# A change to a kernel

A Trainium2 kernel in Tile. Each change is traced through the code before it is run; then its result is given, and at the end why.

## The inputs

From the reference program:

~~~python
D_MODEL = 1024
BATCH = 1
SEQ = 256
DEPTH = 2
DEC_BATCH = 8
DEC_SEQ = 1
PAST_LEN = 1024
PAGE_SIZE = 128
F32 = jnp.float32
RET_HEADS = 4
RET_DK = 128
RET_DV = 128
RET_CHUNK = 128
ROPE_BASE = 10000.0
SSD_HEADS = 16
SSD_HEAD_DIM = 64
SSD_GROUPS = 2
SSD_STATE = 128
SSD_CONV = 4
SSD_CHUNK = 128
SSD_INNER = SSD_HEADS * SSD_HEAD_DIM
SSD_CONV_DIM = SSD_INNER + 2 * SSD_GROUPS * SSD_STATE
SWA_Q_HEADS = 8
SWA_KV_HEADS = 2
SWA_HEAD_DIM = 64
WINDOW = 128
SWA_QBLK = 128
N_BUCKETS = 32
BUCKET_MAX_DIST = 128
D_FF = ((8 * D_MODEL // 3 + 255) // 256) * 256
ALPHA = (2 * DEPTH) ** 0.25
BETA = (8 * DEPTH) ** -0.25
EPS = 1e-5
IN_SIZES = (RET_HEADS * RET_DK, RET_HEADS * RET_DK, RET_HEADS * RET_DV, RET_HEADS * RET_DV,
            SSD_INNER, SSD_CONV_DIM, SSD_HEADS,
            SWA_Q_HEADS * SWA_HEAD_DIM, SWA_KV_HEADS * SWA_HEAD_DIM, SWA_KV_HEADS * SWA_HEAD_DIM,
            3 * D_MODEL)
N_IN = sum(IN_SIZES)
~~~

The reference program's inputs, by name, type and shape:

~~~text
x_prompt: float32 [1, 256, 1024]
x_sample: float32 [8, 1, 1024]
state_ret: float32 [2, 8, 4, 128, 128]
state_ssm: float32 [2, 8, 16, 64, 128]
state_conv: float32 [2, 8, 3, 1536]
cache_swa_k: float32 [2, 8, 128, 2, 64]
cache_swa_v: float32 [2, 8, 128, 2, 64]
w_in: float32 [2, 1024, 8464]
conv_w: float32 [2, 4, 1536]
conv_b: float32 [2, 1536]
dt_bias: float32 [2, 16]
a_log: float32 [2, 16]
d_skip: float32 [2, 16]
ssd_norm_w: float32 [2, 1024]
sinks: float32 [2, 8]
rel_bias: float32 [32, 8]
w_br_ret: float32 [2, 512, 1024]
w_br_ssd: float32 [2, 1024, 1024]
w_br_swa: float32 [2, 512, 1024]
w_out: float32 [2, 1024, 1024]
ln1_g: float32 [2, 1024]
ln1_b: float32 [2, 1024]
ln2_g: float32 [2, 1024]
ln2_b: float32 [2, 1024]
w_ffn_gate: float32 [2, 1024, 2816]
w_ffn_up: float32 [2, 1024, 2816]
w_ffn_down: float32 [2, 2816, 1024]
~~~

## The kernel

This version passes the check below. Parts that the changes do not touch are left out, as marked.

~~~python
import math
from contextlib import ExitStack, nullcontext
import numpy as np
import concourse.bass as bass
import concourse.tile as tile
from concourse import mybir
from concourse._compat import with_exitstack
F32 = mybir.dt.float32
F32R = mybir.dt.float32r
AF = mybir.ActivationFunctionType
ALU = mybir.AluOpType
AX = mybir.AxisListType
PSUM = bass.MemoryType.PSUM
DRAM = bass.MemoryType.DRAM
D = 1024
DEPTH = 2
SEQ = 256
NS = 8
T = SEQ + NS
KB = D // 128
N_IN = 8464
D_FF = 2816
KF = D_FF // 128
ALPHA = (2 * DEPTH) ** 0.25
EPS = 1e-5
PAST = 1024
NEG = -1e30
RSCALE = 128**-0.5
CONV = 1536
QR, KR, VR, GR, ZZ, XBC, DT, QC, KC, GATE = 0, 512, 1024, 1536, 2048, 3072, 4608, 4624, 5136, 5392
def _bucket(dist):
    n, mx = 32, 128
    e = n // 2
    df = np.maximum(dist, 1).astype(np.float32)
    large = e + (np.log(df / np.float32(e)) / np.float32(math.log(mx / e)) * np.float32(n - e)).astype(np.int32)
    return np.where(dist < e, dist, np.minimum(large, n - 1))
def _constants():
    secs = {}
    p = np.arange(128)
    secs["ident"] = np.eye(128)
    secs["ones"] = np.ones((128, 128))
    half = 64
    inv = (10000.0 ** (-np.arange(half) / half)).astype(np.float32)
# ... lines 44 to 79 left out
    off, cols, at = {}, [], 0
# ... lines 81 to 87 left out
_CST, _OFF = _constants()
LOG_GAMMA = [math.log(1.0 - 2.0 ** (-5.0 - h)) for h in range(4)]
class Kern:
    def __init__(self, ctx, tc, a):
        self.ctx, self.tc, self.nc, self.a = ctx, tc, tc.nc, a
        self.last, self.after, self.credit = {}, (), 0
        E = ctx.enter_context
        self.cp = E(tc.tile_pool(name="cp", bufs=1))
        self.xp = E(tc.tile_pool(name="xp", bufs=1))
        self.wp = E(tc.tile_pool(name="wp", bufs=4))
        self.wps, self.nstrip = [self.wp], 0
        self.hp = E(tc.tile_pool(name="hp", bufs=3))
        self.hps, self.nsplit = [self.hp], 0
        self.gp = E(tc.tile_pool(name="gp", bufs=4))
        self.psg = E(tc.tile_pool(name="psg", bufs=4, space=PSUM))
        self.psm = E(tc.tile_pool(name="psm", bufs=4, space=PSUM))
        self.dp = E(tc.tile_pool(name="dp", bufs=2, space=DRAM))
    def mm(self, out, lhsT, rhs, start=True, stop=True):
        return self.nc.tensor.matmul(out, lhsT, rhs, start=start, stop=stop).ins
    def tr(self, out, in_):
        k = in_.shape[0]
        self.nc.tensor.transpose(out, in_, self.c("ident")[:k, :k])
    def c(self, name):
        at, n = _OFF[name]
        return self.cst[:, at : at + n]
    def act(self, out, in_, func=AF.Copy, bias=None, scale=1.0, accum=None):
        kw = {}
        if bias is not None:
            kw["bias"] = bias
        if accum is not None:
            kw["accum_out"] = accum
        i = self.nc.scalar.activation(out=out, in_=in_, func=func, scale=scale, **kw)
        self.last[func] = i.ins
        return i.ins
    def tt(self, out, a, b, op):
        return self.nc.vector.tensor_tensor(out=out, in0=a, in1=b, op=op).ins
    def mul(self, out, a, b):
        self.tt(out, a, b, ALU.mult)
    def add(self, out, a, b):
        self.tt(out, a, b, ALU.add)
    def sub(self, out, a, b):
        self.tt(out, a, b, ALU.subtract)
    def stt(self, out, a, s, b, op0, op1):
        return self.nc.vector.scalar_tensor_tensor(out=out, in0=a, scalar=s, in1=b, op0=op0, op1=op1).ins
    def ts(self, out, a, s1, op0, s2=None, op1=None):
        kw = {"op1": op1} if op1 is not None else {}
        self.nc.vector.tensor_scalar(out=out, in0=a, scalar1=s1, scalar2=s2, op0=op0, **kw)
    def dma(self, out, in_):
        return self.nc.gpsimd.dma_start(out, in_).ins
    def ld(self, out, in_):
        self.nc.sync.dma_start(out, in_)
    def pm(self, name):
        return self.psm.tile([128, 512], F32, tag="m", name=name)
    def pg(self, name):
        return self.psg.tile([128, 512], F32, tag="g", name=name)
    def strip(self, pieces, shape, name):
        pool = self.wps[self.nstrip % len(self.wps)]
        self.nstrip += 1
        t = pool.tile([128, 2048], F32, tag="w", bufs=4 if pool is self.wp else 2, name=name)
# ... lines 147 to 158 left out
    def wsplit(self, raw, shape):
        n = int(np.prod(shape))
        pool = self.hps[self.nsplit % len(self.hps)]
        self.nsplit += 1
        h, l = (pool.tile([128, 1024], F32R, tag=t, bufs=3 if pool is self.hp else 1, name=t) for t in ("wh", "wl"))
        spec = {2: "p (a b) -> p a b", 3: "p (a b c) -> p a b c"}[len(shape)]
        kw = dict(zip("abc", shape))
        kw.pop("abc"[len(shape) - 1])
        hv, lv = h[:, :n].rearrange(spec, **kw), l[:, :n].rearrange(spec, **kw)
        hf = h[:, :n].bitcast(F32).rearrange(spec, **kw)
        with self.tc.high_priority(200):
            self.act(hv, raw)
            self.sub(lv, raw, hf)
        if len(shape) == 3:
            hv = h[:, :n].rearrange("p (a b) -> p a b", a=shape[0])
            lv = l[:, :n].rearrange("p (a b) -> p a b", a=shape[0])
        return hv, lv
    def mm3(self, ps, wh, wl, xh, xl, first, last):
        self.mm(ps, wh, xh, first, False)
        self.mm(ps, wh, xl, False, False)
        self.mm(ps, wl, xh, False, last)
    def xsplit(self, h, l, src):
        self.act(h, src)
        self.sub(l, src, h.bitcast(F32))
    def gemm(self, w, x, ps, first=True, last=True):
        wh, wl = w
        n = len(x)
        for k in range(n):
            self.mm3(ps, wh[:, k], wl[:, k], x[k][0], x[k][1], first and k == 0, last and k == n - 1)
    def gemm_kouter(self, ws, x, pss):
        n = len(x)
        for k in range(n):
            for (wh, wl), ps in zip(ws, pss):
                self.mm3(ps, wh[:, k], wl[:, k], x[k][0], x[k][1], k == 0, k == n - 1)
    def load_x(self):
        nc, a, cp = self.nc, self.a, self.cp
        keep = _OFF["onehot"][0]
        self.cst = cp.tile([128, keep], F32, name="cst")
        nc.sync.dma_start(self.cst[:, 0:128], a["cst"][:, 0:128])
        self.xb = [self.xp.tile([128, KB, T + 2], F32R, name=f"x{c}") for c in "hl"]
        self.xw = [tuple(t[:, k] for t in self.xb) for k in range(KB)]
        self.x = [(h[:, :T], lo[:, :T]) for h, lo in self.xw]
        xt = [self.T4("xt")[:, :D] for _ in range(2)]
        xs = self.T4("xts")[:NS, :D]
        nc.sync.dma_start(xt[0], a["x_prompt"][0, 0:128])
        nc.sync.dma_start(xt[1], a["x_prompt"][0, 128:256])
        nc.sync.dma_start(xs, a["x_sample"][:, 0])
        bias = self.bias_table()
        next(bias)
        self.queue.append(bias)
        for k in range(KB):
            if k == KB - 1:
                self.pump(1)
            ps = self.pm("ps_x")
            for c in range(2):
                self.tr(ps[:, c * 128 : (c + 1) * 128], xt[c][:, k * 128 : (k + 1) * 128])
            self.tr(ps[:, SEQ:T], xs[:, k * 128 : (k + 1) * 128])
            self.xsplit(*self.x[k], ps[:, :T])
        self.eps = cp.tile([128, 2], F32, name="eps")
        self.neg = cp.tile([128, 128], F32R, name="neg")
        self.alpha = [cp.tile([128, 128], F32R, name=f"al{c}") for c in "hl"]
        h, lo = self.alpha
        self.act(h, self.c("ident"), scale=ALPHA)
        self.stt(lo, self.c("ident"), ALPHA, h.bitcast(F32), ALU.mult, ALU.subtract)
        nc.vector.memset(self.neg.bitcast(F32), -1.0 / 128)
        nc.vector.memset(self.eps[:, 0:1], EPS)
        nc.vector.memset(self.eps[:, 1:2], 4.0 * EPS)
    def load_const(self):
        nc, a = self.nc, self.a
        keep = _OFF["onehot"][0]
        nc.sync.dma_start(self.cst[:, 128:], a["cst"][:, 128:keep])
        self.par = [None] * DEPTH
    def params(self, l):
        nc, a, cp = self.nc, self.a, self.cp
        rows = self.T2("par_rows")[:100, :128]
        q = nc.sync.dma_start
        q(rows[0:48], a["conv_w"][l].rearrange("t (b c) -> (t b) c", c=128))
        q(rows[48:60], a["conv_b"][l].rearrange("(b c) -> b c", c=128))
        for n, nm in enumerate(("ln1_g", "ln1_b", "ln2_g", "ln2_b", "ssd_norm_w")):
            q(rows[60 + 8 * n : 68 + 8 * n], a[nm][l].rearrange("(b c) -> b c", c=128))
        ps = self.pm("ps_par")
        self.tr(ps[:, :100], rows)
        t = cp.tile([128, 100], F32, name=f"par{l}")
        self.act(t[:, :60], ps[:, :60], scale=0.5)
        self.act(t[:, 60:], ps[:, 60:100])
        hd = cp.tile([128, 16 + 16 + 8 + 8], F32, name=f"head{l}")
        q(hd[:, 0:16], a["dt_bias"][l].partition_broadcast(128))
        q(hd[:, 16:32], a["a_log"][l].partition_broadcast(128))
        for s in range(2):
            q(
                hd[s * 64 : s * 64 + 64, 32:40],
                a["d_skip"][l].rearrange("(h s) -> s h", s=2)[s].partition_broadcast(64),
            )
        q(hd[:, 40:48], a["sinks"][l].partition_broadcast(128))
        self.act(hd[:, 16:32], hd[:, 16:32], AF.Exp)
        self.par[l] = (t, hd)
    def bias_table(self):
        nc, a = self.nc, self.a
        keep = _OFF["onehot"][0]
        cs0 = self.T2("cs0")[:, : _CST.shape[1] - keep]
        nc.sync.dma_start(cs0, a["cst"][:, keep:])
        oh, sel = cs0[:32, 0:129], cs0[:8, 129:257]
        rb = self.S([32, 8], "rb")
        nc.sync.dma_start(rb, a["rel_bias"])
        row = self.T2("brow")[:8, :385]
        nc.gpsimd.memset(row[:, :383], NEG)
        nc.sync.dma_start(row[:, 383:385], a["sinks"].rearrange("l h -> h l"))
        yield
        ps = self.pm("ps_rb")
        self.mm(ps[:8, :129], rb, oh)
        nc.vector.tensor_copy(out=row[:, 127:256], in_=ps[:8, :129])
        self.bias_s = self.cp.tile([128, 131], F32, name="bias_s")
        ps = self.pm("ps_bs")
        self.mm(ps[:, :129], sel, row[:, 127:256])
        self.mm(ps[:, 129:131], sel, row[:, 383:385])
        self.act(self.bias_s, ps[:, :131])
        self.bias = self.dp.tile([8, 128, 383], F32, name="bias")
        self.ld(self.bias, row[:, :383].unsqueeze(1).to_broadcast([8, 128, 383]))
        yield
    def ln_start(self, l, which):
        self.lnp = self.par[l][0], 60 + 16 * which
        par, g0 = self.lnp
        gb = par[:, g0 : g0 + 16].rearrange("p (b k) -> p k b", b=2)
        h, lo = (t[:, :, T : T + 2] for t in self.xb)
        self.nc.vector.tensor_copy(out=h, in_=gb)
        self.sub(lo, gb, h.bitcast(F32))
        with self.tc.issue_after(self.last[AF.Tanh]):
            self.act(self.rs[:, 0:1], self.eps[:, 0:1], AF.Sqrt)
    def residual(self, m, ps, sums, final=False):
        z, (h, lo) = self.z, self.x[m]
        par, g0 = self.lnp
        if final and m == KB - 1:
            self.sq7 = self.gp.tile([128, T], F32, tag="t", name="sq")
            self.act(z[m], ps)
            self.act(self.sq7, z[m], AF.Square)
            self.add(self.s1, self.s1, z[m])
            self.act(z[m], z[m], AF.Copy, scale=par[:, g0 + m : g0 + m + 1])
            self.pvar = self.pm("ps_var")
            self.by_token(self.pvar, sums, self.c("ones")[:, 0:1], stop=False)
            return
        self.stt(z[m], h.bitcast(F32), ALPHA, ps, ALU.mult, ALU.add)
        self.stt(z[m], lo.bitcast(F32), ALPHA, z[m], ALU.mult, ALU.add)
        if m == 0:
            self.z0 = self.gp.tile([128, T], F32R, tag="z0", bufs=1, name="z0")
            self.act(self.z0, z[0])
            pc = self.pm("ps_c")
            self.shift(pc[:, :T], True)
            self.add(z[0], z[0], pc[:, :T])
            if final:
                self.s1 = self.gp.tile([128, T], F32, tag="s1", bufs=1, name="s1")
                self.act(self.s1, z[0])
        elif m == 1:
            if not final:
                self.s1 = self.gp.tile([128, T], F32, tag="s1", bufs=1, name="s1")
            self.add(self.s1, self.s1 if final else z[0], z[1])
        else:
            self.add(self.s1, self.s1, z[m])
        if sums is not None:
            sq = sums if m == 0 else self.gp.tile([128, T], F32, tag="t", name="sq")
            self.act(sq, z[m], AF.Square)
            if m:
                self.add(sums, sums, sq)
        else:
            if m == 0:
                self.pvar = self.pm("ps_var")
            sq = self.gp.tile([128, T], F32, tag="t", name="sq")
            self.act(sq, z[m], AF.Square)
            self.mm(self.pvar[:, :T], self.c("ones"), sq, m == 0, m == KB - 1)
        g = par[:, g0 + m : g0 + m + 1]
        if final:
            self.act(z[m], z[m], AF.Copy, scale=g)
        else:
            self.act(h, z[m], AF.Copy, scale=g)
            self.stt(lo, z[m], g, h.bitcast(F32), ALU.mult, ALU.subtract)
    def shift(self, ps, first=False):
        self.mm(ps, self.neg, self.z0, first, True)
    def ln_stats(self, sums=None):
        gp = self.gp
        if sums is not None:
            self.pvar = self.pm("ps_var")
            self.mm(self.pvar[:, :T], self.c("ones"), sums)
        ps = self.pm("ps_mu")
        self.mu_mm = self.mm(ps[:, :T], self.c("ones"), self.s1)
        nmu = self.nmu = gp.tile([128, T], F32, tag="s1", bufs=1, name="nmu")
        r = self.rstd = gp.tile([128, T], F32, tag="z0", bufs=1, name="rstd")
        v = self.pvar[:, :T]
        self.act(r, ps[:, :T], AF.Square, scale=1.0 / D)
        self.act(nmu, ps[:, :T], scale=-1.0 / D)
        self.stt(v, v, 1.0 / D, r, ALU.mult, ALU.subtract)
        self.rsqrt(r, v, 1.0, 0)
        with self.tc.issue_after(self.last[AF.Sqrt]):
            self.act(self.rs[:, 0:1], self.eps[:, 0:1], AF.Tanh)
    def ln_finish(self):
        par, g0 = self.lnp
        for k0 in range(0, KB, 2):
            zb = self.zt[:, k0 * T : (k0 + 2) * T].rearrange("p (k t) -> p k t", k=2)
            self.add(zb, zb, self.nmu.unsqueeze(1).to_broadcast([128, 2, T]))
            split = k0 in (6,)
            if split:
                self.mul(zb, zb, self.rstd.unsqueeze(1).to_broadcast([128, 2, T]))
            for k in (k0, k0 + 1):
                z, (h, lo) = self.z[k], self.x[k]
                g, b = (par[:, o + k : o + k + 1] for o in (g0, g0 + 8))
                if split:
                    self.act(h, z, AF.Identity, bias=b, scale=g)
                    i = self.act(z, z, AF.Identity, bias=b, scale=g)
                else:
                    self.stt(z, z, g, self.rstd, ALU.mult, ALU.mult)
                    i = self.act(h, z, AF.Identity, bias=b)
                    j = self.stt(lo, z, b, h.bitcast(F32), ALU.add, ALU.subtract)
            if split:
                h, lo = (t[:, k0 : k0 + 2, :T] for t in self.xb)
                j = self.tt(lo, zb, h.bitcast(F32), ALU.subtract)
        self.normed = i, j
    def unnormed(self, w, after=True):
        ps = self.pg("ps_z")
        with self.tc.issue_after(self.mu_mm) if after else nullcontext():
            self.gemm(w, self.xw, ps[:, : T + 2])
        wc = self.gp.tile([128, 2], F32, tag="wc", bufs=4, name="wc")
        v = self.gp.tile([128, T], F32, tag="t", name="v")
        self.act(wc, ps[:, T : T + 2])
        self.stt(v, self.nmu, wc[:, 0:1], ps[:, :T], ALU.mult, ALU.add)
        self.mul(v, v, self.rstd)
        self.act(v, v, AF.Identity, bias=wc[:, 1:2])
        return v
    def rsqrt(self, out, v, scale, eps):
        self.act(out, v, AF.Sqrt, bias=self.eps[:, eps : eps + 1], scale=scale)
        self.nc.vector.reciprocal(out=out, in_=out)
    def pump(self, n):
        self.credit = self.credit % 1 + n
        while self.credit >= 1 and self.queue:
            g = self.queue[0]
            try:
                with ExitStack() as es:
                    for i in self.after:
                        es.enter_context(self.tc.issue_after(i))
                    next(g)
            except StopIteration:
                self.queue.pop(0)
            self.credit -= 1
    def drain(self, g):
        while g in self.queue:
            self.pump(1)
    def layer(self, l):
        a, tc = self.a, self.tc
        self.rs = self.gp.tile([128, 8], F32, tag="rs", bufs=1, name="rs")
        self.queue = []
        with ExitStack() as es:
            self.mx = es.enter_context(tc.tile_pool(name=f"mx_{l}", bufs=1, reuse_waits="tile"))
            self.st = self.mx
            self.mixers(l)
        with ExitStack() as es:
            self.fp = es.enter_context(tc.tile_pool(name=f"fp_{l}", bufs=1, reuse_waits="tile"))
            self.st = self.fp
            self.hps, self.nsplit = [self.hp] * 3 + [self.fp] * 1, 0
            self.ffn(l)
            self.hps, self.nsplit = [self.hp], 0
    def slot(self, tag, cols, bufs, name, dt=F32):
        return self.mx.tile([128, cols], dt, tag=tag, bufs=bufs, name=name)
    def E8(self, name):
        return self.xp.tile([128, 8 * T], F32, tag="e8", bufs=2, name=name)
    def E4(self, name):
        return self.slot("e4", 4 * T, 3, name)
    def E2(self, name):
        return self.slot("e2", 2 * T, 1, name)
    def E1(self, name):
        return self.slot("e1", T, 4, name)
    def T8(self, name, dt=F32):
        return self.slot("t8", 8 * T, 3, name, dt)
    def T4(self, name):
        return self.slot("t4", 4 * T, 3, name)
    def T2(self, name):
        return self.slot("t2", 2 * T, 6, name)
    def T1(self, name):
        return self.slot("t1", T, 4, name)
    def ST(self, name):
        return self.slot("stg", 512, 2, name)
    def SI(self, name):
        return self.st.tile([128, 4 * T], F32, tag="in", bufs=2, name=name)
    def SO(self, name):
        return self.st.tile([128, 4 * T], F32, tag="out", bufs=2, name=name)
    def S(self, shape, name, tag=None):
        return self.mx.tile(shape, F32, tag=tag or name, bufs=1, name=name)
    def win(self, l, c0, n):
        return self.a["w_in"][l][:, c0 : c0 + n].rearrange("(k p) c -> p k c", p=128)
    def mixers(self, l):
# ... lines 445 to 447 left out
        def unit(raw, u):
            w = self.wsplit(ucol(raw, u), (8, 128))
            ps = self.pg("ps_u")
            self.gemm(w, self.x, ps[:, :T])
            return ps
        def units(c0, n, name, done, kouter=False, unnormed=False):
            for i in range(0, n, 2):
                raw = self.strip([(0, 128, self.win(l, c0 + i * 128, 256))], (8, 256), name)
# ... lines 456 to 459 left out
                if kouter and i == 0:
                    ws = [self.wsplit(ucol(raw, u), (8, 128)) for u in range(2)]
                    pss = [self.pg("ps_u") for _ in range(2)]
                    self.gemm_kouter(ws, self.x, [p[:, :T] for p in pss])
                    for u in range(2):
# ... lines 465 to 476 left out
        for i in range(2):
# ... lines 478 to 485 left out
            for u in range(2):
# ... lines 487 to 490 left out
                else:
                    ps = self.pg("ps_u")
                    self.gemm(w, self.x, ps[:, :T])
                self.act(qc[:, t * T : (t + 1) * T], ps[:, :T])
# ... lines 495 to 502 left out
        put = lambda u, ps: self.act(vr[:, u * T : (u + 1) * T], ps[:, :T])
        units(VR, 2, "w_v", put, False, l > 0)
        if l > 0:
            self.ln_finish()
# ... lines 507 to 513 left out
        wd = self.hp.tile([128, 1024], F32R, tag="wh", name="wd")
# ... lines 515 to 518 left out
        self.sub(wd3[:, :, 16:32], rd, wdf[:, :, 0:16])
        ps = self.pg("ps_dt")
        for k in range(KB):
            self.mm(ps[:, :T], wd3[:, k], self.x[k][0], k == 0, False)
            self.mm(ps[:, :T], wd3[:, k], self.x[k][1], False, k == KB - 1)
        dtf = self.S([32, T], "dtf")
        self.act(dtf, ps[:32, :T])
# ... lines 526 to 541 left out
        def br(s, between=None):
            self.branch(l, 0, 4, lambda s: [(0, 128, half(wr, s))], ret, lambda: self.rhl, (s,), between)
        def gate_y(m, ps):
            zt = self.E1("zt")
            self.silu2(zt, ps[:, :T])
            xm = xs[:, m * T : (m + 1) * T]
            self.mul(xm, xm, zt)
        def finish(g):
            for m in range(4 * g, 4 * g + 4, 2):
                while self.heads < 2 * m + 4:
                    self.pump(1)
                units(ZZ + m * 128, 2, "w_z", lambda u, ps: gate_y(m + u, ps))
            norm = self.ssd_norm(l, g)
            self.queue.append(norm)
            return norm
# ... lines 557 to 571 left out
        for m in range(KB):
            h, lo = mh[:, m * T : (m + 1) * T], ml[:, m * T : (m + 1) * T]
            self.act(h, mix[m], scale=0.5)
            self.stt(lo, mix[m], 0.5, h.bitcast(F32), ALU.mult, ALU.subtract)
            mx.append((h, lo))
        self.ln_start(l, 0)
        wo = a["w_out"][l].rearrange("(k p) c -> p k c", p=128)
        for s in range(4):
            raw = self.strip([(0, 128, wo[:, :, s * 256 : s * 256 + 256])], (8, 256), "w_o")
            for u in range(2):
                w = self.wsplit(ucol(raw, u), (8, 128))
                ps = self.pg("ps_o")
                m = 2 * s + u
                self.gemm(w, mx, ps[:, :T], last=m == 0)
# ... lines 586 to 591 left out
    def branch(self, l, gi, kk, load, gen, hl, parts=(0, 1), between=None):
# ... lines 593 to 597 left out
        for s in parts:
            ths = []
            for i in range(2):
                graw = self.strip([(0, 128, self.win(l, GATE + gi * 1024 + (2 * s + i) * 256, 256))], (8, 256), "w_gate")
                for u in range(2):
                    w = self.wsplit(graw[:, :, u * 128 : (u + 1) * 128], (8, 128))
                    ps = self.pg("ps_gate")
                    self.gemm(w, self.x, ps[:, :T])
                    th = self.gp.tile([128, T], F32, tag="th", bufs=5, name="th")
# ... lines 607 to 614 left out
            for u in range(0, 4, per):
# ... lines 616 to 621 left out
                for v in range(per):
                    m = s * 4 + u + v
                    ps = self.pg("ps_br")
                    wv = tuple(q[:, :, v * 128 : (v + 1) * 128] for q in w)
                    self.gemm(wv, x, ps[:, :T])
                    if first:
                        self.stt(self.mix[m], ths[u + v], 1.0, ps[:, :T], ALU.add, ALU.mult)
                    else:
                        t = self.gp.tile([128, T], F32, tag="t", name="brt")
# ... lines 631 to 633 left out
    def silu2(self, out, ps):
        th = self.gp.tile([128, T], F32, tag="t", name="th2")
        self.act(th, ps, AF.Tanh, scale=0.5)
        self.stt(out, th, 1.0, ps, ALU.add, ALU.mult)
    def rope(self, out, ps):
        sw, t = self.E1("sw"), self.E1("rt")
        self.act(sw[0:64], ps[64:128, :T])
        self.act(sw[64:128], ps[0:64, :T])
        self.mul(t, ps[:, :T], self.c("cos"))
        self.mul(sw, sw, self.c("sin"))
        self.add(out, t, sw)
# ... lines 645 to 648 left out
        ps = self.pm("ps_conv")
# ... lines 650 to 663 left out
    def conv(self, l, m, ps, out):
        par = self.par[l][0]
        acc, th = self.E1("cacc"), self.E1("cth")
        self.act(acc, ps[:, :T], AF.Identity, bias=par[:, 48 + m : 49 + m], scale=par[:, 36 + m : 37 + m])
        self.act(self.craw[:, :, m], ps[:, 253:256])
        self.act(self.craws[:, :, m], ps[:, 256:264])
        for s in range(1, 4):
            w = par[:, (3 - s) * 12 + m : (3 - s) * 12 + m + 1]
            self.stt(acc[:, s:256], ps[:, 0 : 256 - s], w, acc[:, s:256], ALU.mult, ALU.add)
        self.add(acc[:, 256:264], acc[:, 256:264], self.spre[:, m])
        self.act(th, acc, AF.Tanh)
        self.stt(out, th, 1.0, acc, ALU.add, ALU.mult)
    def ssd_decay(self, l, dtf):
# ... lines 677 to 679 left out
        ps = self.pm("ps_dt")
# ... lines 681 to 707 left out
        ps = self.pm("ps_cs")
        self.mm(ps[:, 0:32], self.c("mask")[:, :128], da[:, :32])
        self.mm(ps[:, 32:64], self.c("ones"), da[:, :32])
        cs, ncs = self.S([128, 64], "cs"), self.S([128, 32], "ncs")
        self.act(cs, ps[:, :64])
# ... lines 713 to 719 left out
        ps = self.pm("ps_cst")
# ... lines 721 to 723 left out
        scr = self.dp.tile([32, 128], F32, tag="scr_cs", name="scr_cs")
# ... lines 725 to 728 left out
        ps = self.pm("ps_pk")
# ... lines 730 to 738 left out
        dd = self.dd = self.gp.tile([128, 2, 8, NS], F32, tag="dd", bufs=1, name="dd")
# ... lines 740 to 742 left out
    def ssd(self, l):
# ... lines 744 to 747 left out
        B = lambda g: bc[:, g * T : (g + 1) * T]
        C = lambda g: bc[:, (2 + g) * T : (3 + g) * T]
        dt, dw, ncs, ce, scr = self.decay
        dd = self.dd
        ps = self.pm("ps_craw")
# ... lines 753 to 760 left out
        xd = self.xd = self.gp.tile([128, 8, NS], F32, tag="xd", bufs=1, name="xd")
        self.mul(xd, xs3[:, :, SEQ:T], dd[:, 0])
        yield
        ps = self.pm("ps_bct")
# ... lines 765 to 768 left out
        scb = self.scb = self.dp.tile([NS, 512], F32, tag="scr_bc", name="scr_bc")
# ... lines 770 to 773 left out
        ps = self.pm("ps_cbs")
        self.mm(ps[:, :16], self.c("ones"), cbp.rearrange("p g b -> p (g b)"))
        self.act(cbs.rearrange("p g b -> p (g b)"), ps[:, :16])
        bt = self.T2("btok")[:, :512]
        ps = self.pm("ps_bt")
# ... lines 779 to 790 left out
        for s in range(2):
            xw = self.T4("xw")
            for c in range(2):
# ... lines 794 to 802 left out
                yield
            ps = self.pm("ps_st")
            for m in range(4):
                for c in range(2):
# ... lines 807 to 823 left out
        def load_state(b):
            s0, bb = self.SI("s0")[:, :1024], self.T1("cb")[:, :256]
            self.ld(
                s0.rearrange("p (m n) -> p m n", m=8),
                a["state_ssm"][l, b].rearrange("(m two) p n -> (two p) m n", two=2),
            )
            self.ld(bb, scb[b, 256:512].partition_broadcast(128))
            loaded.append((s0, bb))
# ... lines 832 to 898 left out
    def ssd_norm(self, l, g):
# ... lines 900 to 904 left out
        for m in range(4 * g, 4 * g + 4):
            xm = xs[:, m * T : (m + 1) * T]
            sq = self.T1("ysq")
            self.act(sq, xm, AF.Square)
            if acc is None:
                acc = sq
            else:
                self.add(acc, acc, sq)
        ps = self.pm("ps_rms")
        self.mm(ps[:, :T], self.c("ones"), acc)
        r = self.T1("yr")
        self.rsqrt(r, ps[:, :T], 1.0 / 512, 1)
# ... lines 917 to 925 left out
    def swa(self, l):
# ... lines 927 to 932 left out
        ps = self.pm("ps_ct")
# ... lines 934 to 937 left out
        ps = self.pm("ps_cts")
# ... lines 939 to 941 left out
        self.act(kvs, ps[:NS, :256])
        for src, dst, new, o in ((256, "o_k_p", "o_k_s", 0), (128, "o_v_p", "o_v_s", 128)):
            self.dma(a[dst][l, 0].rearrange("w g d -> w (g d)"), tok[:, src : src + 128])
            self.dma(a[new][l][:, 127].rearrange("b g d -> b (g d)"), kvs[:, o : o + 128])
        yield
# ... lines 947 to 959 left out
        for t in range(4):
            pss = [self.pm("ps_sc") for _ in range(2)]
            for j, n in ((0, 128), (128, 256)):
                for half in range(2):
                    P = slice(half * 64, half * 64 + 64)
                    self.mm(pss[half][:, j : j + n], qc3[P, t, j : j + 128], kT[P, 0:n])
            o = t * 384
            for ps, lg, bias in zip(pss, lgs, biases):
                self.stt(lg[:, o : o + 128], ps[:, :128], 0.125, bias[:, t, 128:256], ALU.mult, ALU.add)
                self.stt(lg[:, o + 128 : o + 384], ps[:, 128:384], 0.125, bias[:, t], ALU.mult, ALU.add)
            yield
        for half in range(2):
# ... lines 972 to 994 left out
            P = slice(half * 64, half * 64 + 64)
# ... lines 996 to 1007 left out
            self.mm(pos[0][P], tok[:, half * 64 : half * 64 + 64], pT[0])
            self.mm(pos[1][P], tok[:, half * 64 : half * 64 + 64], pT[1], True, False)
            self.mm(pos[1][P], tok[:, 128 + half * 64 : 192 + half * 64], pT[2], False, True)
            yield
        for c in range(2):
# ... lines 1013 to 1033 left out
        for k in range(2):
            s = slice(4 * k, 4 * k + 4)
            for half in range(2):
                P = slice(half * 64, half * 64 + 64)
# ... lines 1038 to 1046 left out
        ps = self.pm("ps_ss")
        for b in range(NS):
            P = slice(b % 4 * 32, b % 4 * 32 + 32)
            self.mm(ps[P, 0:128], qz3[:, b], KT3[:, b], b < 4, b > 3)
        self.mm(ps[:, 128:129], qn, self.c("ones")[:, 0:1])
        lg = self.S([128, 129], "lgs", "lgs")
        self.stt(lg, ps[:, :129], 0.125, self.bias_s[:, :129], ALU.mult, ALU.add)
# ... lines 1054 to 1065 left out
        ps = self.pm("ps_pp")
# ... lines 1067 to 1077 left out
        ps = self.pm("ps_so")
        self.mm(ps[:, 0:128], ndt, kvs[:, 128:256], True, False)
        for b in range(NS):
            P = slice(b % 4 * 32, b % 4 * 32 + 32)
            self.mm(ps[P, 0:128], qz3[:, b], vc3[:, b], False, b > 3)
        so = qn
        self.act(so, ps[:, 0:128])
# ... lines 1085 to 1087 left out
        for half in range(2):
            P = slice(half * 64, half * 64 + 64)
            src = heads[P, half * 4 : half * 4 + 4, 0:2]
            hv, lv = (x[P, :, SEQ:T].rearrange("p t (k j) -> p t k j", k=2) for x in (ch, cl))
            self.act(hv, src)
            self.sub(lv, src, hv.bitcast(F32))
        yield
    def ret(self, l):
# ... lines 1096 to 1112 left out
        ps = self.pm("ps_vs")
# ... lines 1114 to 1117 left out
        scv = self.scv = self.dp.tile([NS, 512], F32, tag="scr_v", name="scr_v")
        self.ld(scv, vs)
        ps = self.pm("ps_rs")
# ... lines 1121 to 1130 left out
        def load_state(h):
            s0 = self.SI("rs0")[:, :1024]
            self.ld(s0.rearrange("p (b v) -> p b v", b=8), a["state_ret"][l][:, h].rearrange("b k v -> k b v"))
            loaded.append(s0)
        load_state(0)
        po = [self.pm("ps_ro0"), self.pm("ps_ro1")]
        for h in range(4):
# ... lines 1138 to 1145 left out
            self.mm(po[0][:, q], s[:, 0:128], vt[:, q])
            self.mm(po[1][:, q], s[:, 128:256], vt[:, q], True, False)
            self.mm(po[1][:, q], s[:, 256:384], vt[:, 512 + h * 128 : 640 + h * 128], False, True)
            yield
        qpad = self.T4("qpadr")[:, :1024]
# ... lines 1151 to 1154 left out
        for h in range(4):
# ... lines 1156 to 1158 left out
            for b in range(NS):
                t = h * 8 + b
                P = slice(b % 4 * 32, b % 4 * 32 + 32)
# ... lines 1162 to 1168 left out
        self.ks = self.gp.tile([128, 32], F32, tag="ks", bufs=1, name="ks")
        nc.vector.tensor_copy(out=col(self.ks), in_=qk3[:, 4:8, SEQ:T])
        os, sq = self.S([128, 32], "os"), self.S([128, 32], "osq")
        self.mul(col(sq), qs, col(self.ks))
        ps = self.pm("ps_qkv")
        self.mm(ps[:, 0:32], self.c("ones"), sq)
        self.stt(col(sq), col(ps[:, 0:32]), RSCALE, vs3, ALU.mult, ALU.mult)
        self.tr(ps[:, 96:224], so)
        quad = lambda x: x.rearrange("p (i j) -> p i j", j=4)
        self.mul(
            quad(os), ps[:, 96:228].rearrange("p (j i) -> p i j", j=4)[:, 0:32:4], quad(self.c("gamma"))
        )
        self.add(os, os, sq)
        self.mm(ps[:, 32:64], self.c("ones"), os)
        self.stt(os, ps[:, 32:64], -1.0 / 128, os, ALU.mult, ALU.add)
        self.mul(sq, os, os)
        self.mm(ps[:, 64:96], self.c("ones"), sq)
        yield
        bs, mv = self.S([128, 8, 6], "rbs"), self.S([128, 8, 2], "rmv")
# ... lines 1188 to 1199 left out
        on, nb = self.T4("on"), self.S([128, 8], "nb")
# ... lines 1201 to 1226 left out
    def caches(self, l, after):
        a = self.a
        with self.tc.issue_after(after):
            self.dma(a["o_conv_s"][l][:, 0:2], a["state_conv"][l][:, 1:3])
            for src, dst in (("cache_swa_k", "o_k_s"), ("cache_swa_v", "o_v_s")):
                self.dma(a[dst][l][:, 0:127], a[src][l][:, 1:128])
    def ssm_update(self, l):
        a, dd, xd = self.a, self.dd, self.xd
        def load(b):
            s0, bb = self.SI("s0")[:, :1024], self.fp.tile([128, 256], F32, tag="bb", bufs=2, name="bb")
            self.ld(
                s0.rearrange("p (m n) -> p m n", m=8),
                a["state_ssm"][l, b].rearrange("(m two) p n -> (two p) m n", two=2),
            )
            self.ld(bb, self.scb[b, 0:256].partition_broadcast(128))
            return s0, bb
# ... lines 1243 to 1251 left out
                self.stt(sd[:, q], bb[:, (m // 4) * 128 : (m // 4) * 128 + 128], xd[:, m, b : b + 1], sd[:, q], ALU.mult, ALU.add)
                if m == 3:
                    yield
            last = self.dma(
                a["o_ssm_s"][l, b].rearrange("(m two) p n -> (two p) m n", two=2),
                sd.rearrange("p (m n) -> p m n", m=8),
            )
            yield
        self.caches(l, last)
    def ret_update(self, l):
        a, scv = self.a, self.scv
        def load(h):
            s0 = self.SI("rs0")[:, :1024]
            vb = self.fp.tile([128, 1024], F32, tag="vb", bufs=1, name="vb")
            self.ld(s0.rearrange("p (b v) -> p b v", b=8), a["state_ret"][l][:, h].rearrange("b k v -> k b v"))
            self.ld(
                vb.rearrange("p (b v) -> p b v", b=8),
                bass.AP(tensor=scv.tensor, offset=scv.offset + h * 128, ap=[[0, 128], [512, 8], [1, 128]]),
            )
            return s0, vb
        for h in range(4):
            s0, vb = load(h)
            sn = self.SO("rsn")[:, :1024]
            self.act(sn, s0, AF.Copy, scale=math.exp(LOG_GAMMA[h]))
            for b in range(NS):
                q = slice(b * 128, (b + 1) * 128)
                self.stt(sn[:, q], vb[:, q], self.ks[:, h * 8 + b : h * 8 + b + 1], sn[:, q], ALU.mult, ALU.add)
                if b == 3:
                    yield
            self.dma(a["o_ret_s"][l][:, h].rearrange("b k v -> k b v"), sn.rearrange("p (b v) -> p b v", b=8))
            yield
    def ffn(self, l):
        a, gp = self.a, self.gp
        wg = a["w_ffn_gate"][l].rearrange("(k p) c -> p k c", p=128)
        wu = a["w_ffn_up"][l].rearrange("(k p) c -> p k c", p=128)
        hh = [self.fp.tile([128, T], F32R, name=f"fh{l}_{f}") for f in range(KF)]
        hl = [self.fp.tile([128, T], F32R, name=f"fl{l}_{f}") for f in range(KF)]
        self.queue.append(self.ssm_update(l))
        self.queue.append(self.ret_update(l))
        for s in range(0, KF, 2):
            cs = slice(s * 128, (s + 2) * 128)
            rg = self.strip([(0, 128, wg[:, :, cs])], (8, 256), "w_fg")
            ru = self.strip([(0, 128, wu[:, :, cs])], (8, 256), "w_fu")
            for u in range(2):
                f = s + u
                uc = slice(u * 128, (u + 1) * 128)
                w1, w2 = self.wsplit(rg[:, :, uc], (8, 128)), self.wsplit(ru[:, :, uc], (8, 128))
                if f < 4:
                    pg, pu = self.unnormed(w1, f > 0), self.unnormed(w2)
                    if f == 3:
                        self.ln_finish()
                        self.after = self.normed
                else:
                    pg, pu = self.pg("ps_fg"), self.pg("ps_fu")
                    self.gemm(w1, self.x, pg[:, :T])
                    self.gemm(w2, self.x, pu[:, :T])
                t = self.fp.tile([128, T], F32, tag="ft", bufs=4, name="ft")
                self.act(t, pg[:, :T], AF.Tanh, scale=0.5)
                self.stt(t, t, 1.0, pg[:, :T], ALU.add, ALU.mult)
                self.mul(t, t, pu[:, :T])
                i = self.act(hh[f], t, scale=0.5)
                j = self.stt(hl[f], t, 0.5, hh[f].bitcast(F32), ALU.mult, ALU.subtract)
                if f >= 3:
                    self.after = i, j
                if f >= 3:
                    self.pump(1)
        self.ln_start(l, 1)
        final = l == DEPTH - 1
        sums = self.fp.tile([128, T], F32, name="sums")
        zt = self.E8("z2")
        self.zt = zt
        self.z = [zt[:, m * T : (m + 1) * T] for m in range(KB)]
        wd = a["w_ffn_down"][l].rearrange("(k p) c -> p k c", p=128)
        x = list(zip(hh, hl))
        for s in range(2):
            pss = [(self.pm if s == 0 else self.pg)("ps_fd") for _ in range(4)]
            if s == 1:
                self.pump(1000)
            if s == 1 and final:
                gm, br = self.fp.tile([128, 1024], F32, tag="vb", bufs=1, name="gm"), self.SI("br")[:, :D]
                bs = self.fp.tile([128, 256], F32, name="bs")
                self.ld(gm, a["ln2_g"][l].partition_broadcast(128))
                self.act(gm, gm, scale=-1.0 / D)
                self.ld(br, a["ln2_b"][l].partition_broadcast(128))
                for j in range(4):
                    self.ld(bs[j * 32 : j * 32 + 32], a["ln2_b"][l, j * 256 : (j + 1) * 256].partition_broadcast(32))
            for k0, kk in ((0, 8), (8, 8), (16, 6)):
                for i in range(2):
                    c0 = s * 512 + i * 256
                    raw = self.strip([(0, 128, wd[:, k0 : k0 + kk, c0 : c0 + 256])], (kk, 256), "w_fd")
                    for v in range(2):
                        u = 2 * i + v
                        w = self.wsplit(raw[:, :, v * 128 : (v + 1) * 128], (kk, 128))
                        m = 4 * s + u
                        self.gemm(w, x[k0 : k0 + kk], pss[u][:, :T], k0 == 0, k0 == 16 and m == 0)
                        if final and m == KB - 1 and k0 == 0:
                            self.mm3(pss[u][:, :T], *self.alpha, *self.x[m], False, False)
                        self.pump(1)
                        if k0 == 16:
                            if m:
                                self.shift(pss[u][:, :T])
                            self.residual(m, pss[u][:, :T], sums, final)
                            if final:
                                self.turn(m)
        assert not self.queue
        self.after = ()
        if final:
            self.output(sums, gm, br, bs)
        else:
            self.ln_stats(sums)
    def turn(self, m):
        if m in (0, 6):
            self.pt = [(self.pm if m == 0 else self.pg)("ps_y") for _ in range(2)]
            self.pts = self.pts + [self.pt] if m else [self.pt]
        if m == 0:
            self.pys, self.head = self.pm("ps_ys"), [None, None]
        if m in (4, 5):
            return
        for k in (4, 5, 6) if m == 6 else (m,):
            z = self.z[k]
            for c in range(2):
                t = slice(c * 128, c * 128 + 128)
                q = slice(k % 4 * 128, k % 4 * 128 + 128)
                with self.tc.issue_after(self.head[c]) if k % 4 else nullcontext():
                    i = self.nc.tensor.matmul(
                        self.pt[c][:, q], z[:, t], self.c("ident"), is_transpose=True, start=k % 4 == 0, stop=k == 7 and c == 1
                    )
                    self.head[c] = i.ins
            P, q = slice(k // 2 * 32, k // 2 * 32 + 32), slice(k % 2 * 128, k % 2 * 128 + 128)
            self.mm(self.pys[P, q], z[:, T - 32 : T], self.c("ident"), k % 2 == 0, False)
    def by_token(self, out, src, w, start=True, stop=True):
        for c in range(2):
            with self.tc.issue_after(i) if c else nullcontext():
                i = self.mm(out[:, c : c + 1], src[:, c * 128 : (c + 1) * 128], w, start and c == 0, False)
        with self.tc.issue_after(i):
            for j in range(4):
                self.mm(out[j * 32 : j * 32 + 32, 2:3], src[:, T - 32 : T], w, False, stop)
    def output(self, sums, gm, br, bs):
        a, nc = self.a, self.nc
        one = self.c("ones")[:, 0:1]
        ps = self.pg("ps_st")
        self.by_token(ps, self.s1, one)
        self.by_token(self.pvar, self.sq7, one, start=False)
        mean = lambda out, t, w: self.mm(out, self.s1[:, t : t + out.shape[0]], w, False, True)
        f = [slice(s * 512, (s + 1) * 512) for s in range(2)]
        for c, s in ((0, 0), (1, 0), (0, 1)):
            mean(self.pts[s][c], c * 128, gm[:, f[s]])
            if c:
                for j in range(4):
                    mean(self.pys[j * 32 : j * 32 + 32, 0:256], T - 32, gm[:, j * 256 : (j + 1) * 256])
        st = self.fp.tile([128, 3, 3], F32, name="stat")
        m2, r, q = (st[:, i] for i in range(3))
        self.act(m2, ps[:, 0:3], AF.Square, scale=1.0 / D)
        self.stt(r, self.pvar[:, 0:3], 1.0 / D, m2, ALU.mult, ALU.subtract)
        self.rsqrt(r, r, 1.0, 0)
        self.mul(q, ps[:, 0:3], r)
        y = [self.SO("yt0")[:, :D], self.SO("yt1")[:, :D]]
        t = y[1][:, f[1]]
        self.act(t, gm[:, f[1]], AF.Copy, scale=q[:, 1:2])
        nc.gpsimd.tensor_tensor(out=t, in0=t, in1=br[:, f[1]], op=ALU.add)
        ys = self.SI("yts")[:, :256]
        for c, s in ((0, 0), (1, 0), (1, 1), (0, 1)):
            o = y[c][:, f[s]]
            self.stt(o, self.pts[s][c], r[:, c : c + 1], t if c and s else br[:, f[s]], ALU.mult, ALU.add)
            nc.sync.dma_start(a["o_y_p"][0, c * 128 : (c + 1) * 128, f[s]], o)
            if c and not s:
                self.stt(ys, self.pys[:, 0:256], r[:, 2:3], bs, ALU.mult, ALU.add)
                for j in range(4):
                    q = nc.scalar.dma_start
                    q(a["o_y_s"][:, 0, j * 256 : (j + 1) * 256], ys[j * 32 + 24 : j * 32 + 32])
@with_exitstack
def hybrid_trunk(ctx: ExitStack, tc: tile.TileContext, a):
    k = Kern(ctx, tc, a)
    for l in range(DEPTH):
        k.layer(l)
_INS = [
    "x_prompt", "x_sample", "state_ret", "state_ssm", "state_conv", "cache_swa_k", "cache_swa_v",
    "w_in", "conv_w", "conv_b", "dt_bias", "a_log", "d_skip", "ssd_norm_w", "sinks", "rel_bias",
    "w_br_ret", "w_br_ssd", "w_br_swa", "w_out", "ln1_g", "ln1_b", "ln2_g", "ln2_b",
    "w_ffn_gate", "w_ffn_up", "w_ffn_down",
]
_OUTS = [
    ("o_y_p", (1, 256, 1024)), ("o_y_s", (8, 1, 1024)),
    ("o_ret_p", (2, 1, 4, 128, 128)), ("o_ssm_p", (2, 1, 16, 64, 128)), ("o_conv_p", (2, 1, 3, 1536)),
    ("o_k_p", (2, 1, 128, 2, 64)), ("o_v_p", (2, 1, 128, 2, 64)),
    ("o_ret_s", (2, 8, 4, 128, 128)), ("o_ssm_s", (2, 8, 16, 64, 128)), ("o_conv_s", (2, 8, 3, 1536)),
    ("o_k_s", (2, 8, 128, 2, 64)), ("o_v_s", (2, 8, 128, 2, 64)),
]
def kernel(**inputs):
    import numpy as _np
    import concourse.bacc as _bacc
    import concourse.tile as _tile
    from concourse import mybir as _mybir
    from concourse.bass_utils import run_bass_kernel_spmd as _run
    nc = _bacc.Bacc("TRN2", target_bir_lowering=False, num_devices=1)
    arrays, args = {}, {}
    given = {name: inputs[name] for name in _INS}
    given["cst"] = _CST
    for name, v in given.items():
        v = _np.ascontiguousarray(v)
        arrays[f"in_{name}_dram"] = v
        args[name] = nc.dram_tensor(f"in_{name}_dram", v.shape, _mybir.dt.from_np(v.dtype), kind="ExternalInput").ap()
    for i, (name, shape) in enumerate(_OUTS):
        args[name] = nc.dram_tensor(f"out_{i}_dram", shape, _mybir.dt.float32, kind="ExternalOutput").ap()
    with _tile.TileContext(nc, schedule_with_timeline_sim=True) as tc:
        hybrid_trunk(tc, args)
    r = _run(nc, [arrays], core_ids=[0])
    return tuple(r.results[0][f"out_{i}_dram"] for i in range(len(_OUTS)))
~~~

## The check

Each version is built for the chip and then run in the instruction-level simulator with its race detector on. The run must end, and the outputs must be finite and agree with the reference within bounds. A version can fail by a data race, a semaphore race, a deadlock, NaN or inf, wrong values, a read of memory that it has not written, or a refusal by the build. The simulator fills memory that was never written with NaN and refuses most reads of bytes that still belong to an earlier tile. Tile gives a tile its slot at its first write; tiles of one tag take their slots in the order in which the code first writes them, while other ready work may be reordered; a deadlock over slots is found when the kernel is built. The race detector takes semaphore waits and drains, with what follows from them, as order. Queue order serves between TensorE's matmuls and transposes, except in the row-tile case below; on another engine it does not order a compute instruction's write after an earlier compute instruction's read, whatever the distance. It also counts as data races, when nothing orders them, two engines on one PSUM bank and 32-partition quadrant, reads included; two matmuls from different row tiles of one tiling mode into one bank and quadrant; and two Pool instructions in which different Q7 cores both read or both write the same 16 partitions, the cores being counted from each operand's start partition. A wait on an engine's compute instruction covers its earlier compute instructions. Most reads of SBUF or PSUM bytes last written under another tensor's name are refused, padding included.

## Change 1, to the kernel above

~~~diff
--- before.py
+++ after.py
@@ -288,13 +288,17 @@
         z, (h, lo) = self.z, self.x[m]
         par, g0 = self.lnp
         if final and m == KB - 1:
-            self.sq7 = self.gp.tile([128, T], F32, tag="t", name="sq")
+            self.pstat = self.pm("ps_sum"), self.pm("ps_var")
+            for p, src in zip(self.pstat, (self.s1, sums)):
+                self.by_token(p, src, stop=False)
+            sq, s1 = (self.gp.tile([128, T], F32, tag="t", name="sq") for _ in range(2))
             self.act(z[m], ps)
-            self.act(self.sq7, z[m], AF.Square)
-            self.add(self.s1, self.s1, z[m])
+            self.act(sq, z[m], AF.Square)
+            for p, src in zip(self.pstat, (z[m], sq)):
+                self.by_token(p, src, start=False)
+            self.add(s1, self.s1, z[m])
+            self.s1 = s1
             self.act(z[m], z[m], AF.Copy, scale=par[:, g0 + m : g0 + m + 1])
-            self.pvar = self.pm("ps_var")
-            self.by_token(self.pvar, sums, self.c("ones")[:, 0:1], stop=False)
             return
         self.stt(z[m], h.bitcast(F32), ALPHA, ps, ALU.mult, ALU.add)
         self.stt(z[m], lo.bitcast(F32), ALPHA, z[m], ALU.mult, ALU.add)
@@ -1379,7 +1383,8 @@
                     self.head[c] = i.ins
             P, q = slice(k // 2 * 32, k // 2 * 32 + 32), slice(k % 2 * 128, k % 2 * 128 + 128)
             self.mm(self.pys[P, q], z[:, T - 32 : T], self.c("ident"), k % 2 == 0, False)
-    def by_token(self, out, src, w, start=True, stop=True):
+    def by_token(self, out, src, start=True, stop=True):
+        w = self.c("ones")[:, 0:1]
         for c in range(2):
             with self.tc.issue_after(i) if c else nullcontext():
                 i = self.mm(out[:, c : c + 1], src[:, c * 128 : (c + 1) * 128], w, start and c == 0, False)
@@ -1388,10 +1393,7 @@
                 self.mm(out[j * 32 : j * 32 + 32, 2:3], src[:, T - 32 : T], w, False, stop)
     def output(self, sums, gm, br, bs):
         a, nc = self.a, self.nc
-        one = self.c("ones")[:, 0:1]
-        ps = self.pg("ps_st")
-        self.by_token(ps, self.s1, one)
-        self.by_token(self.pvar, self.sq7, one, start=False)
+        ps, pq = self.pstat
         mean = lambda out, t, w: self.mm(out, self.s1[:, t : t + out.shape[0]], w, False, True)
         f = [slice(s * 512, (s + 1) * 512) for s in range(2)]
         for c, s in ((0, 0), (1, 0), (0, 1)):
@@ -1402,7 +1404,7 @@
         st = self.fp.tile([128, 3, 3], F32, name="stat")
         m2, r, q = (st[:, i] for i in range(3))
         self.act(m2, ps[:, 0:3], AF.Square, scale=1.0 / D)
-        self.stt(r, self.pvar[:, 0:3], 1.0 / D, m2, ALU.mult, ALU.subtract)
+        self.stt(r, pq[:, 0:3], 1.0 / D, m2, ALU.mult, ALU.subtract)
         self.rsqrt(r, r, 1.0, 0)
         self.mul(q, ps[:, 0:3], r)
         y = [self.SO("yt0")[:, :D], self.SO("yt1")[:, :D]]
~~~

### Trace

1. The diff, hunk by hunk.
 - `residual`, branch `final and m == KB - 1`: drops the `self.sq7` tile and the single `self.pvar = self.pm("ps_var")`. It adds `self.pstat = self.pm("ps_sum"), self.pm("ps_var")`, two tiles of tag "m" in `psm` (bufs=4), and takes `sq` and `s1` from `gp` tag "t" (bufs=4). It runs `by_token` over `self.s1`/`sums` and then over `z[m]`/`sq`, and makes `self.s1` the new tile.
 - `by_token`: the `w` argument goes, and `w` becomes a column of "ones".
 - `output` head: drops `self.pg("ps_st")` (a `psg` tile) and two `by_token` calls; `ps, pq = self.pstat`.
 - `output` variance: reads `pq[:, 0:3]` in place of `self.pvar[:, 0:3]`.

2. Names and call signatures. `by_token` is called in the new `residual` twice per loop with `(p, src, stop=False)` and `(p, src, start=False)`. Both calls fit the new signature, and the two calls in `output` that passed `one` are gone. `one` has no other use in the printed body of `output`. `self.pvar` is no longer read when `final`, since `output` is called in place of `ln_stats`. No stale name is left.

3. Accumulation flags. For each of the two banks the first call has start=True and c=0, so its first matmul carries start on all 128 output partitions (lhsT is 128 columns wide, so four quadrants). It clears the bank's bits, and then writes column 0. c=1 writes column 1 without start, where the bits are clear, so it overwrites. The four j matmuls write column 2 in quadrants 0 to 3, each 32 partitions from `src[:, T - 32 : T]`. The second call starts nothing and adds to all three columns. The Trainium skill's page on PSUM says a matmul without the first flag adds where the bit is set and overwrites where it is clear, so sums come out as partial plus last block. `issue_after(i)` keeps the starting matmul ahead within a call; the second call writes the same columns, which Tile tracks as dependencies. The arithmetic is right: sum of z[0..6] plus z[7], and likewise the squares.

4. Is the source intact when it is read? `z[m]` is written by `self.act(z[m], ps)`, read by the Square, by `by_token` and by `self.add(s1, self.s1, z[m])`, and only afterwards rescaled in place by `scale=par[...]`. The write after read is tracked by tile history. The old `self.s1` holds z[0..6]: m=0 copies, m=1 adds, up to m=6. It is read by `by_token` and the add. The new `s1` is fully written by the add before `mean` in `output` reads it. `sums` covers m=0..6 at that point, because the branch returns before the usual accumulation. All are [128, T] fp32 in SBUF, legal for TensorE operands.

5. `gp` tag "t", four slots. Users near the end: `sq` of m=4, 5, 6, each released after its add into `sums`; then the new `sq` and `s1`. The new `sq` is released after its three columns have been accumulated, and `s1` lives through `output`. At most the m=6 tile plus two are needed at a time, so this tag does not starve on its own. `sq` is first written by the Square and `s1` by the add, in code order.

6. `psg`, four slots, in the last half. `s == 1` takes four "ps_fd" for m=4..7. At m=6 `turn` takes two "ps_y" from `psg`, first written after m=4 and m=5 residuals can release two slots. Formerly "ps_st" was a third later tile; now it is gone, so pressure falls here. This tag closes.

7. `psm`, four slots, traced tile by tile in the final layer's down projection.
 - `s == 0`: four "ps_fd" for m=0..3.
 - m=0: "ps_c" in `residual`, released by `self.add(z[0], z[0], pc[:, :T])`.
 - `turn(0)`: `self.pt` is two `self.pm("ps_y")`, then `self.pys = self.pm("ps_ys")`. These three take slots as the m=0..3 inputs are released.
 - m=1, 2, 3: `turn` writes more quarters of the same two banks and of `pys`; no new tile.
 - m=4, 5: `turn` returns. m=6: new `pt` from `psg`, but `self.pys` gets k=4, 5, 6. m=7: k=7.
 - m=7 `residual`: previously one "ps_var", total 3 + 1 = 4. Now "ps_sum" and "ps_var", total 3 + 2 = 5.

8. Can one of the first three be released before "ps_var" is first written? `self.pts[0]` is the m=0 pair. `output` writes both further through `mean(self.pts[s][c], ...)` for (0,0) and (1,0), and reads them in `self.stt(o, self.pts[s][c], r[:, c : c + 1], ...)`. `self.pys` is read in `self.stt(ys, self.pys[:, 0:256], r[:, 2:3], bs, ...)`. Each of these readers takes `r`. `r` is made by `self.stt(r, pq[:, 0:3], 1.0 / D, m2, ...)`, so it needs "ps_var" written. None of the three can go first.

9. Can "ps_sum" be released first instead? Its last reader is `self.mul(q, ps[:, 0:3], r)`, again dependent on `r` and so on `pq`. Even its earlier reader `m2` does not end its life. So the fourth slot is not available either. The cycle is: the first matmul into "ps_var" waits for a tag "m" slot; every holder is released only after an instruction that reads `r`; `r` waits for "ps_var".

10. Could reordering rescue it? Tiles of one tag get slots in the code's order of first writes, and five simultaneous lives do not fit four slots under any order. The idle bank in `psg` cannot serve, since it belongs to another pool. The pool sizes `psg` bufs=4 and `psm` bufs=4 already take the eight banks of 2 KiB that the Trainium skill's page on PSUM gives. The left-out lines are in `mixers`, `strip` and the like; `turn`, `residual`, `output` and the final part of `ffn` are printed in full, so none of them bears on this count.

11. Forecast. Sums, flags, operands and the SBUF tags hold. The fault is five live tiles of tag "m" against four slots, with the fifth needed to release any of the others. It holds on every schedule and is met while the kernel is being built, before any numeric result exists. A deadlock over slots is expected.

Verdict before the run: it deadlocks (chance of passing: 3 in 100).

### Result

The version deadlocked.

~~~text
DeadlockException: Deadlock detected!
Tile ps_var_13854 (needed by I-13861, InstMatmult from kernel.py::106) is waiting for a slot of tag 'm' of pool 'psm' (bufs=4); all of that tag's slots are held by ps_sum_13853, ps_y_13369, ps_y_13370, ps_ys_13371.
If the tiles on a line above must be live at the same time, raise bufs= for their tag or give some of them another tag.
  line 1458, in kernel: with _tile.TileContext(nc, schedule_with_timeline_sim=True) as tc:
~~~

## Trying a fix

Steps 7 to 9 found this: the refused tile ps_var_13854 is the fifth of tag 'm', and the holders ps_sum_13853, ps_y_13369, ps_y_13370 and ps_ys_13371 are the other four. The repair can supply one bank, which psg has once the removed ps_st is gone.

~~~diff
--- before.py
+++ after.py
@@ -289,5 +289,5 @@
         par, g0 = self.lnp
         if final and m == KB - 1:
-            self.pstat = self.pm("ps_sum"), self.pm("ps_var")
+            self.pstat = self.pg("ps_sum"), self.pm("ps_var")
             for p, src in zip(self.pstat, (self.s1, sums)):
                 self.by_token(p, src, stop=False)
~~~

Tag "m" then holds two ps_y, ps_ys and ps_var, four in four slots. In psg the m = 6 pair of ps_y and the m = 7 ps_fd leave a slot for ps_sum once residual(6) has read its ps_fd, and none of those readers needs ps_sum. The start flag clears its own bank only. The remaining risk is a hidden ordering fault among the by_token matmuls or the new s1, which Tile should track. Chance of passing: 88 in 100.

The patched version passed the check.

The run confirms that four tiles of tag `m` fit and that `psg` has room for `ps_sum`; the patched version was not run on a chip. The patch cures the fault for the check and adds no wait by hand. It keeps both early sums of the change and gives up only their sharing of `psm`: the token sums are again in `psg`, where `ps_st` was. Moving `ps_var` instead was not tested. The try says too much of the readers in `psg`: those of the m = 6 pair of `ps_y` take `r`, which comes through `m2` from `ps_sum`. Only the reads of `ps_fd` do without `ps_sum`, and the one in `residual` at m = 6 frees the slot.

## Why change 1 failed

The deciding rule is Tile's: a tile's release depends on all its accessors, so a slot is freed only after the last of them, and a free slot of another pool does not count. Before the change, `self.pg("ps_st")` kept the token sums out of tag `m`, so the pair of `ps_y`, `ps_ys` and `ps_var` just filled its four slots.

On a chip. The build stops while the instructions are being ordered, so no program exists and nothing reaches a chip.

The trace in hindsight. Steps 7 to 9 decided it. Step 5 holds as a count of the tiles that must be live together: the `sq` tiles of m=4, 5 and 6 are freed by adds into `sums` that do not depend on the new tiles, so the tag's four slots cannot deadlock. Nothing in the deciding steps rested on left-out lines. The patched version keeps the flags of step 3 and the source order of step 4 and passes, so both hold in the simulator.

To carry over. When a change takes one more tile from a tag, in SBUF or PSUM, list the tiles of that tag still live there with the last access to each, and see whether those accesses depend on the new tile; count every other pool separately, since its free slot does not help unless the tile is taken from that pool.
